# A change to a kernel

A Trainium2 kernel in raw Bass. Each change is traced through the code before it is run; then its result is given, and at the end why.

## The inputs

From the reference program:

~~~python
D_MODEL = 2048
BATCH = 1
SEQ = 512
DEPTH = 1
DEC_BATCH = 8
DEC_SEQ = 8
PAST_LEN = 2048
PAGE_SIZE = 128
A_WINDOWS = (128, 512, 2048)
A_DILATIONS = (1, 4, 16)
A_GROUPS = 3
A_HEADS = 8
A_HEAD_DIM = 128
A_WIDTH = A_HEADS * A_HEAD_DIM
A_QBLOCK = 128
ATT_SCALE = A_HEAD_DIM ** -0.5
SSM_D_INNER = D_MODEL
SSM_HEAD_DIM = 64
SSM_HEADS = SSM_D_INNER // SSM_HEAD_DIM
SSM_GROUPS = 8
SSM_D_STATE = 128
SSM_CONV_W = 4
SSM_CHUNK = 128
SSM_CONV_DIM = SSM_D_INNER + 2 * SSM_GROUPS * SSM_D_STATE
QKV_WIDTH = A_GROUPS * A_WIDTH
IN_SPLITS = (QKV_WIDTH, QKV_WIDTH, QKV_WIDTH, A_WIDTH, SSM_D_INNER, SSM_CONV_DIM, SSM_HEADS, D_MODEL, D_MODEL)
IN_WIDTH = sum(IN_SPLITS)
NORM_EPS = 1e-6
kernel_name = "hybrid_dilated_attn_ssd_step"
_drawn_inputs = setup_inputs
def setup_inputs(seed: int = 0) -> dict:
    key = jax.random.key(seed)
    ks = jax.random.split(key, 24)
    f32 = jnp.float32
    def nrm(k, shape, s):
        return jax.random.normal(k, shape, f32) * s
    wb = [min(w, PAST_LEN) for w in A_WINDOWS]
    kv_shape = lambda n: (DEPTH, DEC_BATCH, n, 2, A_HEADS, A_HEAD_DIM)
    dt0 = jnp.exp(jax.random.uniform(ks[15], (DEPTH, SSM_HEADS), f32, np.log(1e-3), np.log(1e-1)))
    return {
        "x_prompt": nrm(ks[0], (BATCH, SEQ, D_MODEL), 1.0),
        "x_sample": nrm(ks[1], (DEC_BATCH, DEC_SEQ, D_MODEL), 1.0),
        "cache_a_w128": nrm(ks[2], kv_shape(wb[0]), 1.0),
        "cache_a_w512": nrm(ks[3], kv_shape(wb[1]), 1.0),
        "cache_a_w2048": nrm(ks[4], kv_shape(wb[2]), 1.0),
        "state_conv": nrm(ks[5], (DEPTH, DEC_BATCH, SSM_CONV_W - 1, SSM_CONV_DIM), 1.0),
        "state_ssm": nrm(ks[6], (DEPTH, DEC_BATCH, SSM_HEADS, SSM_HEAD_DIM, SSM_D_STATE), 0.1),
        "c_prompt": nrm(ks[7], (BATCH, D_MODEL), 1.0),
        "c_sample": nrm(ks[8], (DEC_BATCH, D_MODEL), 1.0),
        "w_ada": nrm(ks[9], (DEPTH, D_MODEL, 3 * D_MODEL), 0.2 * D_MODEL ** -0.5),
        "b_ada": nrm(ks[10], (DEPTH, 3 * D_MODEL), 0.01),
        "g_pre": 1.0 + nrm(ks[11], (DEPTH, D_MODEL), 0.05),
        "g_post": 1.0 + nrm(ks[12], (DEPTH, D_MODEL), 0.05),
        "w_in": nrm(ks[13], (DEPTH, D_MODEL, IN_WIDTH), D_MODEL ** -0.5),
        "conv_w": nrm(ks[14], (DEPTH, SSM_CONV_W, SSM_CONV_DIM), SSM_CONV_W ** -0.5),
        "conv_b": nrm(ks[16], (DEPTH, SSM_CONV_DIM), 0.01),
        "dt_bias": dt0 + jnp.log(-jnp.expm1(-dt0)),
        "a_log": jnp.log(jax.random.uniform(ks[17], (DEPTH, SSM_HEADS), f32, 1.0, 16.0)),
        "d_skip": 1.0 + nrm(ks[18], (DEPTH, SSM_HEADS), 0.05),
        "g_ssm": 1.0 + nrm(ks[19], (DEPTH, SSM_D_INNER), 0.05),
        "w_o_a": nrm(ks[20], (DEPTH, A_WIDTH, D_MODEL), A_WIDTH ** -0.5),
        "w_o_b": nrm(ks[21], (DEPTH, SSM_D_INNER, D_MODEL), SSM_D_INNER ** -0.5),
        "w_o": nrm(ks[22], (DEPTH, D_MODEL, D_MODEL), D_MODEL ** -0.5),
    }
def setup_inputs(seed=0):
    import zlib
    import numpy as np
    out = dict(_drawn_inputs(seed))
    spreads = {}
    factors = {'g_post': 8.0, 'conv_b': 3.402, 'd_skip': 8.0, 'g_ssm': 8.0, 'w_o_a': 4.46}
    for name, (base, spread) in spreads.items():
        noise = np.random.default_rng([zlib.crc32(name.encode()), seed]).standard_normal(out[name].shape)
        drawn = base * np.exp(spread * noise) if base else spread * noise
        out[name] = __import__('jax').numpy.asarray(drawn.astype(out[name].dtype))
    for name, factor in factors.items():
        out[name] = (out[name] * factor).astype(out[name].dtype)
    return out
~~~

## The kernel

This version passes the check below. Parts that the changes do not touch are left out, as marked.

~~~python
from contextlib import ExitStack
import concourse.bass as bass
from concourse import mybir
F32 = mybir.dt.float32
F32R = mybir.dt.float32r
ACT = mybir.ActivationFunctionType
ALU = mybir.AluOpType
AX = mybir.AxisListType.X
ds = bass.ds
P = 128
D = 2048
KT = D // P
SEQ = 512
NB = 8
NT = 8
SAMP = NB * NT
TOK = SEQ + SAMP
NSEQ = 1 + NB
GROUPS = ((128, 1), (512, 4), (2048, 16))
H = 8
E = 128
AW = H * E
# ... lines 23 to 28 left out
SH = 32
# ... lines 30 to 33 left out
HALF = TOK // 2
# ... lines 35 to 40 left out
def shape_constants():
# ... lines 42 to 59 left out
    causal = (i[:, None] <= i[None, :]).astype(np.float32)
# ... lines 61 to 67 left out
class Mem:
    def __init__(self, nc, ctx):
        self.nc, self.ctx = nc, ctx
        self.sems = []
# ... lines 72 to 75 left out
    def sem(self, name):
# ... lines 77 to 79 left out
        self.sems.append(self.nc.alloc_semaphore(name=name))
# ... lines 81 to 88 left out
UNITS = ([("q", g, h) for g in (2, 1, 0) for h in range(H)]
# ... lines 90 to 97 left out
A0, B0, O0 = NU1, NU1 + KT, NU1 + 2 * KT
UNITS += [(kind, 0, n) for kind in "ABO" for n in range(KT)]
NU = len(UNITS)
KINDS = [kind for kind, _, _ in UNITS]
# ... lines 102 to 104 left out
KA = AW // P
# ... lines 106 to 112 left out
SLOT_OF = {entry: NADA + i if i else EARLY for i, entry in enumerate(STREAM)}
ENTRY = {s: entry for entry, s in SLOT_OF.items()}
ENTRY.update({s: ("a", n) for n, s in enumerate(ADA_SLOT)})
SLOT, BEFORE, LOADS = [], [], []
# ... lines 117 to 134 left out
def unit_cols(u):
# ... lines 136 to 144 left out
    if kind == "t":
        return COL_DT, SH
    if kind == "r":
        return COL_R + n * P, P
# ... lines 149 to 155 stand in the diff
LAST_DMAS = [{"q": 1, "k": 2, "v": 2}.get(kind, 0) for kind in KINDS]
HEAD_OUT = [16 * sum(HEAD_DMAS[:u + 1]) for u in range(NU)]
LAST_OUT = [16 * sum(LAST_DMAS[:u + 1]) for u in range(NU)]
DCHUNKS = [(s, c) for s in range(NSETS) for c in range(4)]
# ... lines 160 to 171 left out
NEWS0 = VALS0 + grain_half(NGR) + 1
NEWV0 = NEWS0 + 11
FOLD0 = NEWV0 + 9
SORDER = [(4, SEQ, SAMP)] + [(c, c * P, P) for c in range(4)]
# ... lines 176 to 182 stand in the diff
        o = half - BASE[g]
        if g == SG - 1 and o > 8:
            o = 8 + (o - 8) // 2 if o % 2 == 0 else -1
        if 0 <= o <= LAST_O:
            found.append((g, o))
    return found
def phase_all(nc, A, S):
    with ExitStack() as ctx:
        m = Mem(nc, ctx)
        ident, vec = m.sb("ident_sb", [P, P]), m.sb("vec", [P, 240])
        act = m.sb("act", [P, 2 * KT, TOK], F32R)
        raw = m.sb("w_raw", [P, 3, KT, P])
        wh = m.sb("w_hi", [P, 2, KT, P], F32R)
        wl = m.sb("w_lo", [P, 2, KT, P], F32R)
        ev = m.sb("ev", [P, 2, TOK])
        fold = m.sb("fold", [P, SAMP])
        small = m.sb("small", [P, 40])
        causal, ones = m.sb("causal_sb", [P, P]), m.sb("ones_m", [P, P])
        side = m.sb("side", [P, 18432])
        acc = [m.ps(f"acc{i}", (P, 2, 512)) for i in range(2)]
        ps_t, ps_w, ps_s = m.ps("ps_t"), m.ps("ps_w"), m.ps("ps_s", (P, 1024))
        hH, hL = act[:, 0:KT, :], act[:, KT:2 * KT, :]
        oH, oL = act[:, 0:KA, :], act[:, KA:KT, :]
        yraw = side[:, 0:KA * TOK].rearrange("p (k t) -> p k t", t=TOK)
# ... lines 207 to 217 stand in the diff
                return oH[:, k, sl], oL[:, k, sl]
            if kind == "B":
                return y_high(k)[:, sl], y_low(k)[:, sl]
            return hH[:, k, sl], hL[:, k, sl]
        def depth(u):
            return KA if KINDS[u] == "A" else KT
# ... lines 224 to 226 left out
        x = side[:, 0:5 * D].rearrange("p (t d) -> p t d", t=5)
        sq = side[:, 5 * D:6 * D]
# ... lines 229 to 234 left out
        part = side[:, 15456:15712].rearrange("p (a n) -> p a n", a=2)
# ... lines 236 to 302 left out
        def hT_loads(g, k):
            return sum(1 for gg in range(g + 1) for kk in range(4) if (gg, kk) <= (g, k) and hT_buf(gg, kk) == hT_buf(g, k))
        def h0T(g, k):
            i = hT_buf(g, k)
            return (xa_free if g == SG - 1 else spare)[:, 512 + 512 * i:1024 + 512 * i] if i else side[:, 7936:8448]
        X, Y, Z = (ps_t, ps_w), ps_s[:, 0:512], ps_s[:, 512:1024]
        outs = [side[:, D * t:D * (t + 1)] for t in range(5)]
# ... lines 310 to 319 stand in the diff
        w_in, ra_in = sems("w_in0", "w_in1", "w_in2"), sems("ra_in0", "ra_in1", "ra_in2")
        c_act, c_t, v_t, set_up, pool_set = sems("c_act", "c_t", "v_t", "set_up", "pool_set")
        part_c, part_t = sems("part_c", "part_t")
        ada_used, sq_done, root_done, rstd_done, x_scaled = sems("ada_used", "sq_done", "root_done", "rstd_done", "x_scaled")
        mod_done, h_t, h_m, h_f, a_in, a_hi, a_lo = *sems("mod_done", "h_t", "h_m", "h_f"), sems("a_in0", "a_in1", "a_in2", "a_in3"), *sems("a_hi", "a_lo")
        gate_d, gate_out = sems("gate_d", "gate_out")
        hi, lo, used, evac = sems("hi_done", "lo_done", "mm_done", "evac_done")
        stored = sems("stored0", "stored1")
        tok_t, tok_c, tok_out = sems("tok_t", "tok_c", "tok_out")
        smp_t, smp_c, smp_out = sems("smp_t", "smp_c", "smp_out")
        q_in, d_in, n_in, nq_in = sems("q_in0", "q_in1"), sems("d_in0", "d_in1"), *sems("n_in", "nq_in")
        d_mul, d_sum, n_mul, n_sum = sems("d_mul", "d_sum", "n_mul", "n_sum")
        sm_m, sm_x, sm_e, sm_w = sems("sm_m", "sm_x", "sm_e", "sm_w")
        o_add, fold_t, zd_in, os_g, os_out = sems("o_add", "fold_t", "zd_in", "os_g", "os_out")
        qk_in, va_in, za_in, oa_out = sems("qk_in", "va_in", "za_in", "oa_out")
        at_sc, at_m, at_x, at_e, at_i, at_pt, at_pc, at_o, at_on, at_ot, at_g = sems(
            "at_sc", "at_m", "at_x", "at_e", "at_i", "at_pt", "at_pc", "at_o", "at_on", "at_ot", "at_g")
        copied = m.sem("copied")
        dt_d, dt_a, dt_t, dt_c, cs_out = sems("dt_d", "dt_a", "dt_t", "dt_c", "cs_out")
        st_in, ev_s, cv, xa_s = sems("st_in", "ev_s", "cv", "xa_s")
        sel_t, sel_c, conv_out, tt, xd, bt = sems("sel_t", "sel_c", "conv_out", "tt", "xd", "bt")
        csr_in, dd, d4, de, el, e4 = sems("csr_in0", "csr_in1"), *sems("dd", "d4", "de", "el", "e4")
        cb_t, cb_m, md, cs, xe, yt, stt, yd, sd = sems("cb_t", "cb_m", "md", "cs", "xe", "yt", "stt", "yd", "sd")
        hT_in, h0_in = sems("hT_in0", "hT_in1", "hT_in2"), sems("h0_in0", "h0_in1")
        bm, sn_m, sn_t, sn_a, s_out = sems("bm", "sn_m", "sn_t", "sn_a", "s_out")
        st_t, st_c, p_out = sems("st_t", "st_c", "p_out")
# ... lines 346 to 352 stand in the diff
        outp = [A["p_kv128"][0, 0], A["p_kv512"][0, 0], A["p_kv2048"][0, 0]]
        def step_of(half, offset):
            j = half - ATT0 - offset
            return (j // (4 * PACE), j % (4 * PACE) // PACE) if 0 <= j < 4 * H * PACE and j % PACE == 0 else None
# ... lines 357 to 366 stand in the diff
            elif KINDS[u] == "B":
                eng.wait_ge(mr_d, 2 * (u - B0) + 1)
            else:
                eng.wait_ge(evac, EVACS[u])
        @block.sync
        def _(sp):
            def slot_free(s):
# ... lines 374 to 377 left out
                if kind == "u":
                    sp.wait_ge(lo, n + 1)
                    if KINDS[n] == "A":
                        sp.wait_ge(ma_d, n - A0 + 1)
# ... lines 382 to 386 left out
            def weights(u):
# ... lines 388 to 392 left out
                elif kind == "A":
                    sp.dma_start(slot[:, 0:KA * P], A["w_o_a_t"][n]).then_inc(w_in[SLOT[s]], 16)
# ... lines 395 to 405 left out
            for name in ("b_ada", "g_pre", "g_ssm", "conv_b"):
                src = A[name].rearrange("a (r p) -> (a r) p", p=P)
# ... lines 408 to 548 left out
            def carried(g, k):
                older = [(gg, kk) for gg in range(g + 1) for kk in range(4) if (gg, kk) < (g, k) and hT_buf(gg, kk) == hT_buf(g, k)]
# ... lines 551 to 595 left out
            def out_loads(half):
# ... lines 597 to 602 left out
                if half == 2 * A0 - 3:
                    sp.wait_ge(used, A0)
# ... lines 605 to 610 left out
                if half == 2 * A0 + 29:
# ... lines 612 to 615 left out
                    for k in range(KA, KT):
                        y_rows(k)
                for n in range(KT):
                    if half == 2 * (B0 + n) - 1:
                        sp.wait_ge(used, B0)
                        sp.wait_ge(stored[(A0 + n) % 2], 16 * STORES[(A0 + n) % 2][A0 + n])
                        sp.wait_ge(yn, 2 * SG)
                        after(sp, mr_d, 2 * (n - 2) + 1)
# ... lines 624 to 630 stand in the diff
                    for b in range(NB):
                        sp.dma_start(gateS[b * NT:(b + 1) * NT, :], S["gate"][b + 1:b + 2, :].to_broadcast((NT, D))).then_inc(fin_in, 16)
            def seen(u):
                lag = 8 if u < BLOCK0 else 6 if u < A0 + 2 else 2 if u < A0 + 4 else 4
                return max(0, 2 * min(u, NGATE + 2) - 4, 2 * u - lag)
            for u in range(NU + 4):
                if 0 < u < NU:
# ... lines 638 to 640 left out
                if u == 1:
                    sp.wait_ge(h_t, KT)
                    sp.wait_ge(c_act, 1)
                    sp.dma_start(bgate, A["b_ada"][0:1, 2 * D:3 * D].to_broadcast((NSEQ, D))).then_inc(const_in, 16)
# ... lines 645 to 657 left out
                    out_loads(half)
            sp.wait_ge(gg_d, 2)
            sp.dma_start(xT[3], A["x_prompt"][0, 3 * P:4 * P, :]).then_inc(c_in, 16)
            sp.dma_start(xT[4][0:SAMP, :], A["x_sample"].rearrange("b t d -> (b t) d")).then_inc(c_in, 16)
# ... lines 662 to 675 stand in the diff
        @block.gpsimd
        def _(pool):
            nc.gpsimd.memset(eps, EPS).then_inc(pool_set, 1)
            nc.gpsimd.memset(ones[:, :], 1.0).then_inc(pool_set, 1)
            pieces = [(gi, row, n, b) for b in range(NB) for gi, row, n in
                      [(2, 204 * i, 204) for i in range(10)] + [(1, 168 * i, 168) for i in range(3)] + [(0, 0, 120)]]
            def copy(gi, row, n, b):
                src = cache[gi][b:b + 1, NT + row:NT + row + n, :, :, :].rearrange("b s k h e -> (b s k h e)")
                dst = newbuf[gi][b:b + 1, row:row + n, :, :, :].rearrange("b s k h e -> (b s k h e)")
                pool.dma_start(dst.rearrange("(q x) -> q x", q=16), src.rearrange("(q x) -> q x", q=16)).then_inc(copied, 16)
            def ssm(g, o):
                if o == 4:
# ... lines 688 to 691 left out
                    nc.gpsimd.tensor_tensor(Bm, Bt[0:SAMP, 0, :].unsqueeze(1).broadcast_to((SAMP, NB, P)),
                                            owner.unsqueeze(2).broadcast_to((SAMP, NB, P)), ALU.mult).then_inc(bm, 1)
# ... lines 694 to 704 left out
            def weights_low(u):
                cols = unit_cols(u)[1]
# ... lines 707 to 732 left out
        def _(act_e):
# ... lines 734 to 752 left out
            def high(u):
                s, cols, kt = SLOT_OF["u", u], unit_cols(u)[1], depth(u)
                act_e.wait_ge(w_in[SLOT[s]], 16 * (LOADS[s]))
                if u >= 2:
                    act_e.wait_ge(used, u - 1)
                nc.scalar.activation(wh[:, u % 2, 0:kt, 0:cols], raw[:, SLOT[s], 0:kt, 0:cols], ACT.Copy).then_inc(hi, 1)
            def store_rows(u):
# ... lines 760 to 768 left out
                if kind == "v":
                    cols = slice(gi * AW + h * E, gi * AW + (h + 1) * E)
# ... lines 771 to 840 left out
            def softmax(half):
                if half == VALS0 - 1:
                    for t in range(NT):
# ... lines 844 to 846 left out
                        nc.scalar.activation(sc[:, t, :, :], sc[:, t, :, :], ACT.Exp, bias=dst8[:, 0, t:t + 1], scale=SCALE,
                                             accum_out=dst8[:, 2, t:t + 1]).then_inc(sm_e, 1)
                if half == NEWS0 + 8:
                    act_e.wait_ge(sm_x, 3)
                    nc.scalar.activation(fin[:, 9, :], fin[:, 9, :], ACT.Exp, scale=SCALE).then_inc(sm_e, 1)
                    for t in range(NT):
                        act_e.wait_ge(sm_e, NT + 1 + t)
                        nc.scalar.activation(snf[:, t, :], snf[:, t, :], ACT.Exp, bias=fin[:, 3, t:t + 1], scale=SCALE,
                                             accum_out=fin[:, 2, t:t + 1]).then_inc(sm_e, 1)
# ... lines 856 to 863 left out
            def ssm(g, o):
# ... lines 865 to 897 left out
                if o == 17:
                    act_e.wait_ge(st_t, g + 1)
                    nc.scalar.activation(Sout, Y[:, 0:2 * P].rearrange("p (j n) -> p j n", j=2), ACT.Copy).then_inc(st_c, 1)
# ... lines 901 to 903 left out
                    nc.scalar.activation(ysq, yT, ACT.Square).then_inc(ysq_d, 1)
# ... lines 905 to 909 left out
                if o == 20:
                    act_e.wait_ge(yr, 2 * g + 2)
                    for j in range(2):
                        nc.scalar.activation(ysq[:, j, :], yT[:, j, :], ACT.Copy, scale=vec[:, 64 + 2 * g + j:65 + 2 * g + j]).then_inc(yn, 1)
            def split_oa():
                act_e.wait_ge(used, A0)
                for k in range(KA):
                    if k == 4:
                        high(A0 + 1)
                    act_e.wait_ge(a_in[k % 4], 16 * (k // 4 + 1))
                    src = xa2[:, 0, k, :] if k < 4 else oL[:, k, :].bitcast(F32)
                    nc.scalar.activation(oH[:, k, :], src, ACT.Copy).then_inc(a_hi, 1)
            def split_y(k):
                act_e.wait_ge(a_in[k % 4], 16 * (k // 4 + 3))
                if k >= KA:
# ... lines 925 to 942 stand in the diff
                split_h(k)
            high(1)
            for u in range(NU):
                if u == A0:
                    split_oa()
                if u and u - 1 in HEAD_ROWS:
# ... lines 949 to 958 stand in the diff
                dt_part(2 * u)
                for g, o in ssm_steps(2 * u):
                    ssm(g, o)
                for k in range(KA):
                    if u == A0 + 2 + k:
                        split_y(k)
# ... lines 965 to 972 stand in the diff
                    store_samples(u - 1)
                attention(2 * u + 1)
                softmax(2 * u + 1)
# ... lines 976 to 989 stand in the diff
        @block.tensor
        def _(pe):
            ps_h = [a[:, :, :].rearrange("p a n -> p (a n)") for a in acc]
            pe.wait_ge(c_act, 1)
            for k in range(KT):
                mm = nc.tensor.transpose(ps_t[:, k * NSEQ:(k + 1) * NSEQ], cact[:, k * P:(k + 1) * P], ident[0:NSEQ, 0:NSEQ])
            mm.then_inc(c_t, 1)
            pe.wait_ge(set_up, 2)
            def vectors():
                pe.wait_ge(v_in, 80)
                nc.tensor.transpose(ps_w[:, 0:112], vrows, ident[0:112, 0:112])
                nc.tensor.transpose(ps_w[:, 128:256], cwrows, ident[:, :]).then_inc(v_t, 1)
            def partial_sums(src, n):
                for k in range(KT):
                    q = 32 * (k % 4)
                    mm = nc.tensor.matmul(ps_s[q:q + 32, (n % 2) * 512:(n % 2) * 512 + P], c32[:, k, :], raw[:, SLOT[src], k, :],
                                          start=(k < 4), stop=(k >= KT - 4))
                mm.then_inc(ada_used, 1)
            def both_halves(u, k):
                c, cols, last = u % 2, unit_cols(u)[1], depth(u) - 1
                if u == 0 and k == 0:
                    pe.wait_ge(lo, 1)
                pe.wait_ge(a_lo, FIRST_LOW[u] + k + 1)
                for part in range(2):
                    out = acc[c][0:cols, part, 0:HALF]
                    high, low = operand(u, k, slice(part * HALF, (part + 1) * HALF))
                    nc.tensor.matmul(out, wh[:, c, k, 0:cols], high, start=(k == 0), stop=False)
                    nc.tensor.matmul(out, wh[:, c, k, 0:cols], low, start=False, stop=False)
                    mm = nc.tensor.matmul(out, wl[:, c, k, 0:cols], high, start=False, stop=(k == last))
# ... lines 1019 to 1032 left out
            def columns(k):
                if k:
                    pe.wait_ge(h_f, k)
                for t in range(5):
                    n = P if t < 4 else SAMP
                    mm = nc.tensor.transpose(ps_h[1][:, t * P:t * P + n], x[0:n, t, k * P:(k + 1) * P], ident[0:n, 0:n])
# ... lines 1039 to 1054 left out
            for k in range(KT - 3, KT):
                mm = both_halves(0, k)
            mm.then_inc(used, 1)
# ... lines 1058 to 1063 left out
            def gate_rows(n):
                pe.wait_ge(part_c, NADA + n + 1)
                if n:
                    pe.wait_ge(gate_d, n)
# ... lines 1068 to 1077 stand in the diff
                            mm = both_halves(u, k)
                        mm.then_inc(used, 1)
                    return
                out = acc[c][0:cols, half, 0:HALF]
                for k in range(kt):
                    high, low = operand(u, k, slice(half * HALF, (half + 1) * HALF))
                    nc.tensor.matmul(out, wh[:, c, k, 0:cols], high, start=(k == 0), stop=False)
                    nc.tensor.matmul(out, wh[:, c, k, 0:cols], low, start=False, stop=False)
                    mm = nc.tensor.matmul(out, wl[:, c, k, 0:cols], high, start=False, stop=(k == kt - 1))
                if half == 1:
                    mm.then_inc(used, 1)
            def token_rows(u):
                n = HEAD_ROWS.index(u)
                pe.wait_ge(evac, EVACS[u])
                pe.wait_ge(smp_c, sum(1 for v in LAST_ROWS if v < u))
                for t in range(4):
                    mm = nc.tensor.transpose(ps_t[:, t * P:(t + 1) * P], ev[:, u % 2, t * P:(t + 1) * P], ident[:, :])
                mm.then_inc(tok_t, 1)
            def sample_rows(u):
                pe.wait_ge(evac, EVACS[u])
                if u:
                    pe.wait_ge(smp_c, sum(1 for v in LAST_ROWS if v < u))
                if u in HEAD_ROWS:
                    pe.wait_ge(tok_c, HEAD_ROWS.index(u) + 1)
                nc.tensor.transpose(ps_t[0:SAMP, 0:P], ev[:, u % 2, SEQ:TOK], ident[:, :]).then_inc(smp_t, 1)
            def attention(half):
# ... lines 1104 to 1123 left out
                if at := step_of(half, 2):
                    n = 4 * at[0] + at[1]
                    pe.wait_ge(at_e, n + 1)
                    for y in range(6):
                        mm = nc.tensor.transpose(ps_s[:, y * P:(y + 1) * P], prow[:, y * P:(y + 1) * P], ident[:, :])
# ... lines 1129 to 1141 left out
            def fold_halves():
                pe.wait_ge(o_add, 5)
                for t in range(NT):
                    mm = nc.tensor.matmul(ps_t[:, t * SAMP:(t + 1) * SAMP], og[:, 0, t, :], fold[:, :], start=True, stop=True)
                mm.then_inc(fold_t, 1)
            def dt_columns():
                pe.wait_ge(dt_d, 5)
                pe.wait_ge(at_pc, 4 * H)
                for c, t0, n in SORDER:
                    mm = nc.tensor.transpose(Y[0:n, c * SH:(c + 1) * SH], dtv[:, t0:t0 + n], ident[0:SH, 0:SH])
                for c, t0, n in SORDER:
                    mm = nc.tensor.transpose(Z[0:n, c * SH:(c + 1) * SH], csv[:, t0:t0 + n], ident[0:SH, 0:SH])
                mm.then_inc(dt_t, 1)
            def columns_of(g, i):
# ... lines 1156 to 1163 left out
                for q in range(3):
                    mm = nc.tensor.transpose(X[i % 2][0:n, q * P:(q + 1) * P], xa[:, q, t0:t0 + n], ident[:, :])
# ... lines 1166 to 1175 left out
            def outputs(g, i):
# ... lines 1177 to 1188 left out
                for h in range(4):
                    out = Y[64 * (h % 2):64 * (h % 2) + 64, (h // 2) * P:(h // 2) * P + n]
                    mm = nc.tensor.matmul(out, xdt[0:n, i, h, :], dec[0:n, h, 0:n], start=True, stop=(i < 2))
                    if i >= 2:
                        mm = nc.tensor.matmul(out, St[:, h * 64:(h + 1) * 64], Cs[:, h, :], start=False, stop=True)
                if i:
                    j, half = (i - 1) // 2, (i - 1) % 2
                    pe.wait_ge(rc, 4 * g + i)
                    mm = nc.tensor.matmul(Y[:, 2 * P + j * SAMP + half * 32:2 * P + j * SAMP + half * 32 + 32], carry,
                                          ident[:, :].rearrange("p (b c) -> p b c", c=32)[:, :, 24:32], start=True, stop=True)
                if i < 4:
                    pe.wait_ge(hT_in[hT_buf(g, i)], 16 * hT_loads(g, i))
                    for b4 in range(4):
                        last = SEQ + (4 * (i % 2) + b4 + 1) * NT
                        mm = nc.tensor.matmul(Y[32 * b4:32 * b4 + 32, 3 * P:4 * P], xa[:, 3, last - 32:last],
# ... lines 1204 to 1224 left out
            def ssm(g, o):
                if o == 2:
# ... lines 1227 to 1231 left out
                    for q in range(4):
                        mm = nc.tensor.transpose(X[1][0:27, q * P:(q + 1) * P], sel[:, q, :], ident[:, :])
                    mm.then_inc(sel_t, 1)
# ... lines 1235 to 1243 left out
                if o == 17:
# ... lines 1245 to 1247 left out
                    for j in range(2):
                        mm = nc.tensor.transpose(Y[:, j * P:(j + 1) * P], St[:, j * P:(j + 1) * P], ident[:, :])
                    mm.then_inc(st_t, 1)
                if o == 18:
                    pe.wait_ge(ysq_d, g + 1)
                    pe.wait_ge(st_c, g + 1)
                    pe.wait_ge(sn_a, 4 * g + 4)
                    pe.wait_ge(pool_set, 2)
                    for half, bank in enumerate((Y, Z)):
                        for j in range(2):
# ... lines 1258 to 1273 stand in the diff
                if u and u - 1 in HEAD_ROWS:
                    token_rows(u - 1)
                attention(2 * u)
                if 2 <= u <= NGATE + 1:
# ... lines 1278 to 1288 left out
                    gate(u - 1)
                if u == FOLD0 // 2:
                    pe.wait_ge(smp_c, len(LAST_ROWS))
# ... lines 1292 to 1300 stand in the diff
            STT, TC = nc.vector.scalar_tensor_tensor, nc.vector.tensor_copy
            dve.wait_ge(c_t, 1)
            nc.vector.memset(side[:, 14944:15456], 0.0).then_inc(set_up, 1)
            dve.wait_ge(set_up, 1)
            nc.vector.tensor_copy(c32[:, :, 0:NSEQ], ps_t[:, 0:KT * NSEQ].rearrange("p (k s) -> p k s", s=NSEQ)).then_inc(set_up, 1)
            TT(pick, ident[:, 0:NSEQ], ident[:, 32:32 + NSEQ], ALU.add).then_inc(set_up, 1)
            for q in (2, 3):
                dve.wait_ge(set_up, q + 1)
                TT(pick, pick, ident[:, 32 * q:32 * q + NSEQ], ALU.add).then_inc(set_up, 1)
            TT(fold[:, :], ident[:, 0:SAMP], ident[:, SAMP:P], ALU.add).then_inc(set_up, 1)
            dve.wait_ge(v_t, 1)
            TC(vec[:, 0:112], ps_w[:, 0:112]).then_inc(set_up, 1)
            TC(vec[:, 112:240], ps_w[:, 128:256]).then_inc(set_up, 1)
            dve.wait_ge(set_up, 8)
            TS(b1, vec[:, KT:2 * KT], 1.0, None, ALU.add).then_inc(set_up, 1)
            dve.wait_ge(set_up, 9)
            def partials(n):
# ... lines 1318 to 1320 left out
                nc.vector.tensor_copy(part[:, n % 2, :], ps_s[:, (n % 2) * 512:(n % 2) * 512 + P]).then_inc(part_c, 1)
            def modulate(n):
                k = n // 2
                dve.wait_ge(part_t, n + 1)
                src = (ps_t, ps_w)[n % 2][:, 0:NSEQ]
                if n % 2 == 0:
                    TS(mod[:, k, 0:NSEQ], src, vec[:, k:k + 1], None, ALU.add).then_inc(mod_done, 1)
                else:
                    TS(mod[:, k, NSEQ:2 * NSEQ], src, b1[:, k:k + 1], vec[:, 48 + k:49 + k], ALU.add, ALU.mult).then_inc(mod_done, 1)
            def low(k):
# ... lines 1331 to 1639 left out
            def ssm(g, o):
# ... lines 1641 to 1673 left out
                if o == 19:
# ... lines 1675 to 1677 left out
                    TT(yT, yT, rst.unsqueeze(1).broadcast_to((P, 2, TOK)), ALU.mult).then_inc(yr, 1)
            def gate_a(n):
# ... lines 1680 to 1682 left out
                dve.wait_ge(used, u + 1)
                dve.wait_ge(ra_in[SLOT[s]], 16 * sum(1 for v in range(A0, u + 1) if SLOT[SLOT_OF["u", v]] == SLOT[s]))
# ... lines 1685 to 1688 left out
            def gate_b(n):
                u = B0 + n
                c = u % 2
                dve.wait_ge(used, u + 1)
                dve.wait_ge(mr_in[n % 2], 32 * (n // 2 + 1))
                if n < 2:
                    dve.wait_ge(stored[c], 16 * STORES[c][A0 + KT - 2 + n])
                else:
                    dve.wait_ge(mr_d, 2 * n - 2)
                TT(ev[:, c, :].rearrange("p (a n) -> p a n", a=2), acc[c][:, :, 0:HALF],
                   rbs[:, n % KA, :].rearrange("p (a n) -> p a n", a=2), ALU.mult).then_inc(mr_d, 1)
                dve.wait_ge(mr_d, 2 * n + 1)
# ... lines 1701 to 1707 stand in the diff
                TT(oL[:, k, :], src, oH[:, k, :].bitcast(F32), ALU.subtract).then_inc(a_lo, 1)
            def low_y(k):
# ... lines 1710 to 1724 stand in the diff
            for half in range(2 * NU):
                u = half // 2
                if half % 2 == 0 and u:
                    if KINDS[u - 1] == "A":
                        gate_a(u - 1 - A0)
                    if KINDS[u - 1] == "B":
                        gate_b(u - 1 - B0)
                if u == A0 and half % 2 == 0:
                    for k in range(KA):
# ... lines 1734 to 1752 left out
                if half % 2 and KINDS[u - 1] == "x":
# ... lines 1754 to 1757 left out
                if half % 2:
                    for k in range(KA):
                        if u == A0 + 2 + k:
                            low_y(k)
# ... lines 1762 to 1793 stand in the diff
         "d_skip", "g_ssm")
OUTS = (("y_prompt", (1, SEQ, D)), ("y_sample", (NB, NT, D)),
        ("p_kv128", (1, 1, 128, 2, H, E)), ("p_kv512", (1, 1, 512, 2, H, E)), ("p_kv2048", (1, 1, 512, 2, H, E)),
        ("p_conv", (1, 1, CW - 1, CONV)), ("p_ssm", (1, 1, SH, 64, 128)),
        ("s_kv128", (1, NB, 128, 2, H, E)), ("s_kv512", (1, NB, 512, 2, H, E)), ("s_kv2048", (1, NB, 2048, 2, H, E)),
        ("s_conv", (1, NB, CW - 1, CONV)), ("s_ssm", (1, NB, SH, 64, 128)))
def build(nc, A):
    S = {"gate": nc.dram_tensor("gate", (NSEQ, D), F32).ap(),
         "projT": nc.dram_tensor("projT", (INW, TOK), F32).ap(),
         "csT": nc.dram_tensor("csT", (SH, TOK), F32).ap(),
         "ynT": nc.dram_tensor("ynT", (D, TOK), F32).ap(),
# ... lines 1805 to 1809 left out
def layouts(inputs):
    import numpy as np
    def tiles(w):
        k, n = w.shape
        return np.ascontiguousarray(w.reshape(k // P, P, n // P, P).transpose(2, 1, 0, 3)).reshape(n // P, P, (k // P) * P)
    w = inputs["w_in"][0]
    out = {"w_ada_t": tiles(inputs["w_ada"][0]),
           "w_in_t": tiles(np.concatenate([w[:, :COL_DT], w[:, COL_R:]], axis=1)),
           "w_dt_t": np.ascontiguousarray(w[:, COL_DT:COL_R].reshape(KT, P, SH).transpose(1, 0, 2)).reshape(P, KT * SH)}
    caches = [inputs["cache_a_w128"][0], inputs["cache_a_w512"][0], inputs["cache_a_w2048"][0]]
    keys = np.empty((NSETS, 4, P, 16 * E), np.float32)
    vals = np.empty((NSETS, 4, P, 32 * 64), np.float32)
    for s, (gi, cls, _) in enumerate(SETS):
        d = GROUPS[gi][1]
        rows = caches[gi][:, cls:cls + (P - 1) * d + 1:d]
# ... lines 1825 to 1832 stand in the diff
    states = inputs["state_ssm"][0].reshape(2, 4, SG, 2, 2, 64, P)
    out["state_t"] = np.ascontiguousarray(states.transpose(2, 3, 0, 6, 1, 4, 5)).reshape(SG, 4, P, 4 * P)
    return out
def kernel(**inputs):
    import numpy as np
# ... lines 1838 to 1840 left out
    arrays, A = {}, {}
    for name in NAMES:
        arrays[f"in_{name}"] = np.ascontiguousarray(inputs[name])
# ... lines 1844 to 1847 left out
    for name, a in arrays.items():
        A[name[3:]] = nc.dram_tensor(name, a.shape, mybir.dt.from_np(a.dtype), kind="ExternalInput").ap()
    for name, shape in OUTS:
        A[name] = nc.dram_tensor(f"out_{name}", shape, F32, kind="ExternalOutput").ap()
# ... lines 1852 to 1854 left out
~~~

## The check

Each version is built for the chip and then run in the instruction-level simulator with its race detector on. The run must end, and the outputs must be finite and agree with the reference within bounds. A version can fail by a data race, a semaphore race, a deadlock, NaN or inf, wrong values, a read of memory that it has not written, or a refusal by the build. The simulator fills memory that was never written with NaN and refuses most reads of bytes that still belong to an earlier tile.

## Change 1, to the kernel above

~~~diff
--- before.py
+++ after.py
@@ -149,7 +149,7 @@
     return n * P, P
 STORED = [kind in "qkzrA" for kind in KINDS]
 STORES = [[sum(1 for v in range(u + 1) if v % 2 == c and STORED[v]) for u in range(NU)] for c in range(2)]
-EVACS = [sum(1 for v in range(u + 1) if KINDS[v] not in "AB") for u in range(NU)]
+EVACS = [sum(1 for v in range(u + 1) if KINDS[v] not in "ABO") for u in range(NU)]
 HEAD_ROWS = [u for u, kind in enumerate(KINDS) if kind in "kv"]
 LAST_ROWS = [u for u, kind in enumerate(KINDS) if kind in "qkv"]
 HEAD_DMAS = [{"k": 1, "v": 2}.get(kind, 0) for kind in KINDS]
@@ -176,7 +176,9 @@
 BASE = [2 * (UNIT["x", g, 3] + 1) for g in range(SG)]
 LAST_O = 21
 SPLIT_OA, SPLIT_Y, SPLIT_M = KT, KT + KA, 2 * KT + KA
-FIRST_LOW = {0: 0, A0: SPLIT_OA, B0: SPLIT_Y, O0: SPLIT_M}
+FIRST_LOW = {0: 0, A0: SPLIT_OA, B0: SPLIT_Y}
+LAST_B = [k for j in range(KA) for k in (KA + j, j)]
+OG = 4
 def ssm_steps(half):
     found = []
     for g in range(SG):
@@ -207,11 +209,20 @@
         rbs = side[:, KA * TOK:2 * KA * TOK].rearrange("p (k t) -> p k t", t=TOK)
         mix = side[:, 9216:18432].rearrange("p (k t) -> p k t", t=TOK)
         def y_high(k):
-            return act[:, KT + k if k < KA else k - KA, :]
+            return act[:, KT + 2 * k if k < KA else 2 * (k - KA), :]
         def y_low(k):
-            return act[:, KT + KA + k if k < KA else k, :]
+            return act[:, KT + 2 * k + 1 if k < KA else 2 * (k - KA) + 1, :]
         def y_raw(k):
             return y_low(k).bitcast(F32) if k < KA else yraw[:, k - KA, :]
+        def m_tile(n):
+            row = 2 * (n % KA) + KT * (n // KA)
+            return act[:, row:row + 2, :].rearrange("p a t -> p (a t)")
+        def m_high(n):
+            return m_tile(n)[:, 0:TOK]
+        def m_low(n):
+            return m_tile(n)[:, TOK + SAMP:2 * TOK]
+        def m_sample(n):
+            return m_tile(n)[:, SEQ:TOK + SAMP]
         def operand(u, k, sl):
             kind = KINDS[u]
             if kind == "A":
@@ -310,10 +321,13 @@
         gpost, gateP, gateS = (side[:, D * i:D * (i + 1)] for i in (5, 6, 7))
         xT = ([raw[:, i, :, :].rearrange("p k n -> p (k n)") for i in range(3)]
               + [side[:, 16384:18432], gpost])
-        osq = fold
         fstat = small[:, 0:15].rearrange("p (t a) -> p t a", a=3)
-        fsum = vec[:, 0:5 * KT].rearrange("p (t a) -> p t a", a=KT)
-        junk = causal
+        fsum = vec[:, 0:5 * OG].rearrange("p (t a) -> p t a", a=OG)
+        o_stage, junk = ev[:, 0, 0:512], ev[:, 1, 0:512]
+        o_banks = [ps_t[:, :], ps_w[:, :], Y, Z, acc[1][:, 0, :], acc[1][:, 1, :]]
+        s_banks = [acc[0][:, 0, :], acc[0][:, 1, :]]
+        def o_bank(g, t):
+            return o_banks[(4 * g + t) % 6] if t < 4 else s_banks[g % 2][0:SAMP, :]
         def sems(*names):
             return [m.sem(n) for n in names]
         c_in, v_in, x_in, const_in = sems("c_in", "v_in", "x_in", "const_in")
@@ -346,7 +360,7 @@
         yz, ysq_d, ss_t, rt, yr, yn, y_out = sems("yz", "ysq_d", "ss_t", "rt", "yr", "yn", "y_out")
         ma_d, mr_in, mr_d = m.sem("ma_d"), sems("mr_in0", "mr_in1"), m.sem("mr_d")
         rc = m.sem("rc")
-        o_t, o_c, fin_in, gg_d, f_sum, f_s, f_p, f_d, f_out = sems("o_t", "o_c", "fin_in", "gg_d", "f_sum", "f_s", "f_p", "f_d", "f_out")
+        o_t, o_s, o_f, o_c, y_free, fin_in, gg_d, f_sum, f_s, f_p, f_d, f_out = sems("o_t", "o_s", "o_f", "o_c", "y_free", "fin_in", "gg_d", "f_sum", "f_s", "f_p", "f_d", "f_out")
         block = ctx.enter_context(nc.Block())
         cache = [A["cache_a_w128"][0], A["cache_a_w512"][0], A["cache_a_w2048"][0]]
         newbuf = [A["s_kv128"][0], A["s_kv512"][0], A["s_kv2048"][0]]
@@ -357,10 +371,6 @@
         def after(eng, sem, n):
             if n > 0:
                 eng.wait_ge(sem, n)
-        def out_bank(v, t):
-            if v % 2 == 0:
-                return ps_s[0:P if t < 4 else SAMP, t * P:(t + 1) * P]
-            return ps_t[:, t * P:(t + 1) * P] if t < 4 else ps_w[0:SAMP, 0:P]
         def free_bank(eng, u):
             if KINDS[u] == "A":
                 eng.wait_ge(ma_d, u - A0 + 1)
@@ -624,7 +634,7 @@
                         sp.dma_start(mix[:, n, :], S["maT"][n * P:(n + 1) * P, :]).then_inc(mr_in[n % 2], 16)
                         sp.dma_start(rbs[:, n % KA, :], S["projT"][COL_R + D + n * P:COL_R + D + (n + 1) * P, :]).then_inc(mr_in[n % 2], 16)
                 if half == 2 * O0 + 1:
-                    sp.wait_ge(a_lo, SPLIT_M + KT)
+                    sp.wait_ge(a_lo, SPLIT_M + 2 * KT)
                     sp.wait_ge(gate_out, 16)
                     sp.dma_start(gpost, A["g_post"][0:1, :].to_broadcast((P, D))).then_inc(fin_in, 16)
                     sp.dma_start(gateP, S["gate"][0:1, :].to_broadcast((P, D))).then_inc(fin_in, 16)
@@ -662,14 +672,18 @@
             sp.wait_ge(lo, NU)
             for t in range(3):
                 sp.dma_start(xT[t], A["x_prompt"][0, t * P:(t + 1) * P, :]).then_inc(x_in, 16)
-            for t in (0, 1, 2, 4, 3):
+            for t in (0, 1, 2, 4):
                 if t < 4:
                     sp.wait_ge(f_d, t + 1)
                     sp.dma_start(A["y_prompt"][0, t * P:(t + 1) * P, :], outs[t]).then_inc(f_out, 16)
                 else:
                     sp.wait_ge(f_p, 1)
                     sp.dma_start(A["y_sample"].rearrange("b t d -> (b t) d"), outs[4][0:SAMP, :]).then_inc(f_out, 16)
-            sp.wait_ge(f_out, 5 * 16)
+            for part in range(2):
+                cols = slice(part * D // 2, (part + 1) * D // 2)
+                sp.wait_ge(f_d, 4 + part)
+                sp.dma_start(A["y_prompt"][0, 3 * P:4 * P, cols], outs[3][:, cols]).then_inc(f_out, 16)
+            sp.wait_ge(f_out, 6 * 16)
             sp.wait_ge(conv_out, SG * 6 * 16)
             sp.wait_ge(s_out, SG * 32)
             sp.wait_ge(p_out, SG * 32)
@@ -925,18 +939,19 @@
                     act_e.wait_ge(used, B0)
                 nc.scalar.activation(y_high(k), y_raw(k), ACT.Copy).then_inc(a_hi, 1)
             def split_m(n):
-                act_e.wait_ge(used, O0)
+                act_e.wait_ge(y_free, 2 * (n % KA) + 2)
                 act_e.wait_ge(mr_d, 2 * n + 2)
-                nc.scalar.activation(hH[:, n, :], mix[:, n, :], ACT.Copy).then_inc(a_hi, 1)
-            def squares(v):
-                act_e.wait_ge(o_c, 2 * v + 2)
-                if v == 0:
-                    act_e.wait_ge(f_sum, 1)
-                for t in range(5):
-                    n = P if t < 4 else SAMP
-                    if 5 * v + t:
-                        act_e.wait_ge(sq_done, 5 + 5 * v + t)
-                    nc.scalar.activation(junk[0:n, :], out_bank(v, t), ACT.Square, accum_out=fsum[0:n, t, v:v + 1]).then_inc(sq_done, 1)
+                nc.scalar.activation(m_high(n), mix[:, n, :], ACT.Copy).then_inc(a_hi, 1)
+            def sample_out(g):
+                act_e.wait_ge(o_t, 4 * g + 1)
+                after(act_e, o_f, g)
+                nc.scalar.activation(o_stage, s_banks[g % 2], ACT.Copy).then_inc(o_s, 1)
+            def squares(g, t):
+                n = P if t < 4 else SAMP
+                act_e.wait_ge(f_sum, 1)
+                act_e.wait_ge(sq_done, 5 + 5 * g + t)
+                act_e.wait_ge(o_c, 5 * g + t + 1)
+                nc.scalar.activation(junk[0:n, :], o_bank(g, t), ACT.Square, accum_out=fsum[0:n, t, g:g + 1]).then_inc(sq_done, 1)
             for k in range(KT):
                 if k == 0:
                     high(0)
@@ -949,10 +964,12 @@
                     store_rows(u - 1)
                 if KINDS[u - 1] == "A":
                     store_a(u - 1 - A0)
+                if u == O0 - 1:
+                    for n in range(KA):
+                        split_m(n)
                 if u == O0:
-                    for n in range(KT):
-                        if n == 6:
-                            high(O0 + 1)
+                    high(O0 + 1)
+                    for n in range(KA, KT):
                         split_m(n)
                 attention(2 * u)
                 softmax(2 * u)
@@ -965,8 +982,13 @@
                 if u == B0:
                     for k in range(KA, KT):
                         split_y(k)
-                if KINDS[u] not in "AB":
+                if KINDS[u] not in "ABO":
                     store_unit(u)
+                group = (u - O0) // 4 if u >= O0 and (u - O0) % 4 == 3 else -1
+                if group >= 0:
+                    sample_out(group)
+                    squares(group, 0)
+                    squares(group, 1)
                 if u + 2 < NU and u + 1 not in (A0, O0):
                     high(u + 2)
                 if u and u - 1 in LAST_ROWS:
@@ -976,14 +998,13 @@
                 dt_part(2 * u + 1)
                 for g, o in ssm_steps(2 * u + 1):
                     ssm(g, o)
-                if u >= O0 + 2:
-                    squares(u - O0 - 2)
-            squares(KT - 2)
-            squares(KT - 1)
+                if group >= 0:
+                    for t in (2, 3, 4):
+                        squares(group, t)
             act_e.wait_ge(f_sum, 2)
             nc.scalar.activation(fstat[:, :, 1], fstat[:, :, 0], ACT.Sqrt, bias=eps, scale=1.0 / D).then_inc(root_done, 1)
             act_e.wait_ge(rstd_done, 3)
-            act_e.wait_ge(o_c, 2 * KT)
+            act_e.wait_ge(o_c, 5 * OG)
             nc.scalar.activation(outs[4][0:SAMP, :], outs[4][0:SAMP, :], ACT.Copy, scale=fstat[0:SAMP, 4, 2:3]).then_inc(f_s, 1)
             act_e.wait_ge(tok_out, HEAD_OUT[NU - 1])
             act_e.wait_ge(smp_out, LAST_OUT[NU - 1])
@@ -1068,10 +1089,19 @@
                 nc.tensor.matmul(ps_w[0:NSEQ, 0:P], pick, part[:, n % 2, :], start=True, stop=True).then_inc(part_t, 1)
             def multiply(u, half):
                 c, cols, kt = u % 2, unit_cols(u)[1], depth(u)
+                if KINDS[u] == "O":
+                    out_steps(u, half)
+                    return
                 if half == 0:
                     pe.wait_ge(lo, u + 1)
                     if u >= 2:
                         free_bank(pe, u - 2)
+                if u == O0 - 1:
+                    if half == 0:
+                        last_b()
+                    else:
+                        pe.sem_inc(used, 1)
+                    return
                 if u in FIRST_LOW:
                     if half == 0:
                         for k in range(kt):
@@ -1258,16 +1288,56 @@
                             mm = nc.tensor.matmul(bank[:, 0:HALF], ones[:, :], ysq[:, j, half * HALF:(half + 1) * HALF],
                                                   start=(j == 0), stop=(j == 1))
                     mm.then_inc(ss_t, 1)
-            def back(v):
-                u = O0 + v
-                pe.wait_ge(evac, EVACS[u])
-                if v >= 2:
-                    pe.wait_ge(o_c, 2 * (v - 1))
-                    pe.wait_ge(sq_done, 5 + 5 * (v - 1))
-                for t in range(5):
-                    n = P if t < 4 else SAMP
-                    mm = nc.tensor.transpose(out_bank(v, t), ev[:, u % 2, t * P:t * P + n], ident[:, :])
-                mm.then_inc(o_t, 1)
+            def last_b():
+                u = O0 - 1
+                c = u % 2
+                for k in LAST_B:
+                    for part in range(2):
+                        out = acc[c][:, part, 0:HALF]
+                        high, low = operand(u, k, slice(part * HALF, (part + 1) * HALF))
+                        nc.tensor.matmul(out, wh[:, c, k, :], high, start=(k == LAST_B[0]), stop=False)
+                        nc.tensor.matmul(out, wh[:, c, k, :], low, start=False, stop=False)
+                        mm = nc.tensor.matmul(out, wl[:, c, k, :], high, start=False, stop=(k == LAST_B[-1]))
+                    mm.then_inc(y_free, 1)
+            def fold_samples(g):
+                pe.wait_ge(o_s, g + 1)
+                nc.tensor.matmul(o_bank(g, 4), fold[:, :], o_stage, start=True, stop=True).then_inc(o_f, 1)
+            def out_steps(u, half):
+                g, quad = (u - O0) // 4, (u - O0) % 4
+                if half == 0:
+                    pe.wait_ge(lo, u + 1)
+                for kk in (2 * half, 2 * half + 1):
+                    k = 4 * quad + kk
+                    whk = wh[:, u % 2, 4 * kk:4 * kk + 4, :].rearrange("p a n -> p (a n)")
+                    wlk = wl[:, u % 2, 4 * kk:4 * kk + 4, :].rearrange("p a n -> p (a n)")
+                    if g == 0:
+                        pe.wait_ge(a_lo, SPLIT_M + 2 * k + 2)
+                    if k == 0 and g == 0:
+                        pe.wait_ge(mr_d, 2 * (KT - 2) + 1)
+                    if k == 0 and g == 1:
+                        pe.wait_ge(mr_d, 2 * KT)
+                    if k == 0 and g >= 2:
+                        pe.wait_ge(sq_done, 5 + 5 * (g - 1))
+                    nc.tensor.matmul(s_banks[g % 2], m_sample(k), whk, start=(k == 0), stop=False)
+                    mm = nc.tensor.matmul(s_banks[g % 2], m_sample(k), wlk, start=False, stop=(k == KT - 1))
+                    if k == KT - 1:
+                        mm.then_inc(o_t, 1)
+                    for t in range(4):
+                        out, tok = o_bank(g, t), slice(t * P, (t + 1) * P)
+                        older = 4 * g + t - 6
+                        if k == 0 and older >= 0:
+                            pe.wait_ge(sq_done, 5 + 5 * (older // 4) + older % 4 + 1)
+                        nc.tensor.matmul(out, m_high(k)[:, tok], whk, start=(k == 0), stop=False)
+                        nc.tensor.matmul(out, m_low(k)[:, tok], whk, start=False, stop=False)
+                        mm = nc.tensor.matmul(out, m_high(k)[:, tok], wlk, start=False, stop=(k == KT - 1))
+                        if k == KT - 1 and t < 3:
+                            mm.then_inc(o_t, 1)
+                    if k == 0 and g:
+                        fold_samples(g - 1)
+                if half == 1:
+                    mm.then_inc(used, 1)
+                if u == NU - 1 and half == 1:
+                    fold_samples(g)
             for u in range(NU):
                 if u:
                     multiply(u, 0)
@@ -1292,9 +1362,6 @@
                     fold_halves()
                 if u == BLOCK0 + 4:
                     dt_columns()
-                if u > O0:
-                    back(u - 1 - O0)
-            back(KT - 1)
         @block.vector
         def _(dve):
             TT, TS, TR = nc.vector.tensor_tensor, nc.vector.tensor_scalar, nc.vector.tensor_reduce
@@ -1701,7 +1768,9 @@
                 TT(mix[:, n, :], mix[:, n, :], ev[:, c, :], ALU.add).then_inc(mr_d, 1)
             def low_m(n):
                 dve.wait_ge(a_hi, SPLIT_M + n + 1)
-                TT(hL[:, n, :], mix[:, n, :], hH[:, n, :].bitcast(F32), ALU.subtract).then_inc(a_lo, 1)
+                high = m_high(n).bitcast(F32)
+                TT(m_sample(n)[:, SAMP:2 * SAMP], mix[:, n, SEQ:TOK], high[:, SEQ:TOK], ALU.subtract).then_inc(a_lo, 1)
+                TT(m_low(n), mix[:, n, 0:SEQ], high[:, 0:SEQ], ALU.subtract).then_inc(a_lo, 1)
             def low_oa(k):
                 dve.wait_ge(a_hi, SPLIT_OA + k + 1)
                 src = xa2[:, 0, k, :] if k < 4 else oL[:, k, :].bitcast(F32)
@@ -1710,15 +1779,17 @@
                 dve.wait_ge(a_hi, SPLIT_Y + k + 1)
                 TT(y_low(k), y_raw(k), y_high(k).bitcast(F32), ALU.subtract).then_inc(a_lo, 1)
             outP = side[:, 0:4 * D].rearrange("p (t d) -> p t d", t=4)
-            def copy_out(v):
-                dve.wait_ge(o_t, v + 1)
-                cols = slice(v * P, (v + 1) * P)
-                src, smp = (ps_t[:, :], ps_w[0:SAMP, 0:P]) if v % 2 else (ps_s[:, 0:512], ps_s[0:SAMP, 512:640])
-                if v == 0:
-                    dve.wait_ge(gg_d, 2)
-                TT(outP[:, :, cols], src.rearrange("p (t c) -> p t c", t=4), gateP[:, cols].unsqueeze(1).broadcast_to((P, 4, P)),
-                   ALU.mult).then_inc(o_c, 1)
-                TT(outs[4][0:SAMP, cols], smp, gateS[0:SAMP, cols], ALU.mult).then_inc(o_c, 1)
+            def gated_out(g):
+                cols = slice(512 * g, 512 * g + 512)
+                dve.wait_ge(gg_d, 2)
+                for t in range(4):
+                    if t < 3:
+                        dve.wait_ge(o_t, 4 * g + t + 2)
+                    else:
+                        dve.wait_ge(used, O0 + 4 * g + 4)
+                    TT(outP[:, t, cols], o_bank(g, t), gateP[:, cols], ALU.mult).then_inc(o_c, 1)
+                dve.wait_ge(o_f, g + 1)
+                TT(outs[4][0:SAMP, cols], o_bank(g, 4), gateS[0:SAMP, cols], ALU.mult).then_inc(o_c, 1)
             grains = {}
             for n in range(NGR):
                 grains.setdefault(grain_half(n), []).append(n)
@@ -1762,32 +1833,34 @@
                 if half == 2 * B0:
                     for k in range(KA, KT):
                         low_y(k)
+                if half == 2 * O0 - 2:
+                    for n in range(KA):
+                        low_m(n)
                 if half == 2 * O0:
-                    for n in range(KT):
+                    for n in range(KA, KT):
                         low_m(n)
                 if half == 2 * O0 + 2:
-                    dve.wait_ge(a_lo, SPLIT_M + KT)
+                    dve.wait_ge(a_lo, SPLIT_M + 2 * KT)
                     nc.vector.memset(fsum, 0.0).then_inc(f_sum, 1)
-                if half % 2 == 0 and u - 2 >= O0:
-                    copy_out(u - 2 - O0)
                 if half == 2 * O0 + 3:
                     dve.wait_ge(fin_in, 16 * (2 + NB))
                     TT(gateP, gateP, gpost, ALU.mult).then_inc(gg_d, 1)
                     TT(gateS[0:SAMP, :], gateS[0:SAMP, :], gpost[0:SAMP, :], ALU.mult).then_inc(gg_d, 1)
-            copy_out(KT - 2)
-            copy_out(KT - 1)
-            dve.wait_ge(sq_done, 5 + 5 * KT)
+                if u >= O0 and (u - O0) % 4 == 3 and half % 2:
+                    gated_out((u - O0) // 4)
+            dve.wait_ge(sq_done, 5 + 5 * OG)
             TR(fstat[:, :, 0], fsum, AX, ALU.add).then_inc(f_sum, 1)
             dve.wait_ge(root_done, 3)
             nc.vector.reciprocal(fstat[:, :, 2], fstat[:, :, 1]).then_inc(rstd_done, 1)
             dve.wait_ge(rstd_done, 3)
-            dve.wait_ge(o_c, 2 * KT)
-            for t in range(4):
-                if t == 0:
-                    dve.wait_ge(x_in, 128)
-                if t == 3:
-                    dve.wait_ge(c_in, 80)
+            dve.wait_ge(o_c, 5 * OG)
+            dve.wait_ge(x_in, 128)
+            for t in range(3):
                 STT(outs[t], outs[t], fstat[:, t, 2:3], xT[t], ALU.mult, ALU.add).then_inc(f_d, 1)
+            dve.wait_ge(c_in, 80)
+            for piece in range(2):
+                cols = slice(piece * D // 2, (piece + 1) * D // 2)
+                STT(outs[3][:, cols], outs[3][:, cols], fstat[:, 3, 2:3], xT[3][:, cols], ALU.mult, ALU.add).then_inc(f_d, 1)
 NORM_ORDER = [[], [], [], [], [], [0, 1], [2, 3], [4, 5], [6, 7], [8], [9], [10], [11], [12], [13], [14]]
 NAMES = ("x_prompt", "x_sample", "cache_a_w128", "cache_a_w512", "cache_a_w2048", "state_ssm",
          "c_prompt", "c_sample", "b_ada", "g_pre", "g_post", "conv_w", "conv_b", "dt_bias", "a_log",
@@ -1825,8 +1898,9 @@
         keys[s] = rows[:, :, 0].reshape(NB, 2, 4, 16, H, E).transpose(2, 1, 0, 4, 3, 5).reshape(4, P, 16 * E)
         vals[s] = rows[:, :, 1].reshape(NB, 2, 64, H, 4, 32).transpose(4, 1, 0, 3, 5, 2).reshape(4, P, 32 * 64)
     out["keys_t"], out["vals_t"] = keys, vals
-    for name in ("w_o_a", "w_o_b", "w_o"):
+    for name in ("w_o_a", "w_o_b"):
         out[name + "_t"] = tiles(inputs[name][0])
+    out["w_o_t"] = np.ascontiguousarray(inputs["w_o"][0].reshape(4, 4, P, OG, 512).transpose(3, 0, 2, 1, 4)).reshape(KT, P, 4 * 512)
     order = [[conv_tile(g, q) for q in range(4)] for g in range(SG)]
     rows = inputs["state_conv"][0].reshape(NB, CW - 1, CONV // P, P)[:, :, order]
     out["state_conv_t"] = np.ascontiguousarray(rows.transpose(2, 4, 3, 0, 1)).reshape(SG, P, 4 * NB * (CW - 1))
~~~

### Trace

1. Hunks in order.
   - EVACS drops "O" units.
   - FIRST_LOW loses O0. LAST_B and OG=4 are new.
   - `y_high`/`y_low` interleave over rows of `act`. `m_tile`, `m_high`, `m_low` and `m_sample` are new views of `act`.
   - `osq` goes and `fsum` shrinks to 5x4. `o_stage` and `junk` become halves of `ev`. `o_banks` and `s_banks` name all eight PSUM banks.
   - Semaphores o_s, o_f and y_free are added, and `out_bank` is removed.
   - SP waits for a_lo at SPLIT_M + 2 * KT instead of SPLIT_M + KT and stores the last prompt tile in two pieces.
   - ACT: `split_m` waits on y_free, `sample_out` is new, `squares` goes per bank.
   - PE: `multiply` diverts O units to `out_steps` and unit O0-1 to `last_b`, with `pe.sem_inc(used, 1)`. `back` goes.
   - DVE: `low_m` does two subtractions, `gated_out` replaces `copy_out`, the tail is split.
   - The host relays `w_o`.

2. Layout of m. KA=8, TOK=576, SAMP=64. `m_tile(n)` is 1152 elements: high 0:576, sample low 576:640, prompt low 640:1152. `m_sample` = 512:640, which is sample high then sample low, 128 columns. `low_m` writes `m_sample(n)[:, 64:128]` from `mix[:, n, 512:576]`, and `m_low` has 512 columns. Every byte of m that `out_steps` reads has a writer, either `split_m` or `low_m`. The shapes agree.

3. Are y rows overwritten before their last read? m tile 0 is rows 0,1, which is y tile 8. Tile 7 is rows 14,15, y tile 15. Tile 8 is rows 16,17, y tile 0. LAST_B is 8,0,9,1,...,15,7, each with `mm.then_inc(y_free, 1)`. `split_m(n)` waits `2 * (n % KA) + 2`: 2 for n=0, 16 for n=7, 2 for n=8. Tile 8+j frees at count 2j+1 and tile j at 2j+2. The skill's TensorE page says matmuls complete in program order, so earlier B units are done as well. The y_free wait closes this one.

4. y in-place pairing: `y_raw(k)` for k<8 is `y_low(k)`, rows 17,19,...,31, and highs go to 16,18,...,30. For k>=8 the rows are 0..15, and the printed `act_e.wait_ge(used, B0)` protects oH and oL. These are disjoint.

5. `pe.sem_inc(used, 1)` for unit O0-1 sits on no matmul. The Trainium skill's PSUM page says an increment on a sequencer instruction is not a completion signal. Who trusts `used` >= O0? `gate_b(15)` on DVE does, but `low_m(7)` comes earlier on DVE and waits a_hi of `split_m(7)`, which waited y_free>=16, the last matmul. `high(O0+1)` on ACT also follows `split_m(7)`. Those two consumers are covered indirectly. Whether the increment can overtake the completion increment of unit O0-2 and meet a wait for O0-1 remains a possible semaphore fault. With 96 matmuls between and a 64-deep queue it is physically unlikely.

6. Which `acc` pair does each late unit use? `c = u % 2`, so the parity of O0 matters. O0 = NU1 + 32. The definition of NU1 is left out, but the widths constrain the units: q, k, v give 3 x 24 = 72 tiles, the attention gate 8, the SSM z 16, conv 32, the two D gates 32, total 160. `w_in_t` holds those, and "t" is one more unit with SH columns. If each tile is one unit, NU1 = 161 and O0 = 193, odd. Unit O0-1 = 192 then writes `acc[0]`, and O0-2 = 191 writes `acc[1]`.

7. What does `out_steps(O0, 0)` wait for before its first write? For k=0, g=0: `lo` >= O0+1, `a_lo` >= SPLIT_M+2, and `mr_d` >= 2*(16-2)+1 = 29. It then issues `nc.tensor.matmul(s_banks[g % 2], m_sample(k), whk, start=(k == 0), stop=False)`, with `s_banks[0]` = `acc[0][:, 0, :]`. mr_d = 29 is the first operation of `gate_b(14)`, which reads the accumulator of unit O0-2. By step 6 that is `acc[1]`, not `acc[0]`.

8. When is `acc[0]` of unit 192 read? `gate_b(15)` runs on DVE at half 2*O0 with `TT(ev[:, c, :]..., acc[c][:, :, 0:HALF], ...)` and raises mr_d to 31. DVE order before it is `gate_b(14)` (29, 30), then `low_m(0)` to `low_m(7)` at half 2*O0-2, then `gate_b(15)`. The a_lo value PE needs for k=0 comes from `low_m(0)`, before that read.

9. Does another wait order them? `lo` >= O0+1 comes from `weights_low(O0)`, which follows `high(O0)`, issued at u=O0-2. The k=1 step waits on `low_m(1)`, again earlier. The first wait implying `gate_b(15)` is `mr_d` >= 2*KT at g == 1, or a_lo of n=15 at k=15; both stand after the writes to `s_banks[0]`. So with O0 odd the matmul with start=True and the DVE read of the same bank have no order. PE needs only low_m(0), while DVE still has seven `low_m` calls before reading, so unit 192's first half is overwritten too.

10. The opposite parity, for fairness: with O0 even, `acc[0]` would be freed by 29, and `acc[1]`, first used at g=1 with t=0,1, by 32. The waits fit only that reading. No printed line pads the units to an even count.

11. Other banks: ps_t, ps_w, Y, Z at g=0 have their earlier readers ahead of the B units. Reuse waits for group g: `older = 4*g+t-6`; g=1,t=2 gives older 0, wait sq_done 6, the first square. g=3,t=3 gives 9, group 2 tile 1, wait 5+10+2=17. `squares` follows `gated_out` through o_c, so both readers are done.

12. Sample chain: `sample_out(g)` waits o_t 4g+1, and `fold_samples(g)` waits o_s g+1 and overwrites the same bank after ACT copied it. It comes after k=0 of group g+1, on the other `s_bank`; for g>=2 the wait 5+5(g-1) covers group g-2's squares. The last fold is at NU-1, half 1. ACT's squares 0 and 1 in group g need o_c, and for their tiles DVE's `gated_out` waits for gg_d and o_t, which need no squares of that group; its o_f wait comes after those o_c increments. No cycle appears.

13. Tail: f_d counts 3 then 5, and SP waits 4 and 5; f_out is 4+2 = 6 increments of 16. The host order of `w_o` gives unit 4g+quad, partition p, kk, 512 columns, matching `whk`.

14. Weighing: the fault at the first O matmul depends on the unit count, which the widths put at 161 though the line is unseen. If that holds, the overwrite of `acc[0]` is met on every schedule, ahead of the possible semaphore question in step 5. The forecast is a data race between PE and DVE on `acc[0]`.

Verdict before the run: it fails with a data race (chance of passing: 33 in 100).

### Result

The version failed with a semaphore race.

~~~text
SemaphoreRace: PE (I-27395) increments semaphore 136:mm_done from 192 to 193 and is not ordered after Activation (I-5251)'s wait for it >= 192, which can be met by PE (I-27296) (incremented it to 192) and also by this update: on hardware the wait may pass after either.
~~~

## Trying a fix

Step 5 named this increment and left it open. I-27395 is `pe.sem_inc(used, 1)` raising `mm_done` to 193; I-27296 is the completion of unit O0-2 raising it to 192; I-5251 fits `high(O0)`, which waits for 192. The 193 also fixes O0 as odd, so the overwrite of steps 7 to 9 needs mending too.

~~~diff
--- before.py
+++ after.py
@@ -325,6 +325,6 @@
         fsum = vec[:, 0:5 * OG].rearrange("p (t a) -> p t a", a=OG)
         o_stage, junk = ev[:, 0, 0:512], ev[:, 1, 0:512]
-        o_banks = [ps_t[:, :], ps_w[:, :], Y, Z, acc[1][:, 0, :], acc[1][:, 1, :]]
-        s_banks = [acc[0][:, 0, :], acc[0][:, 1, :]]
+        o_banks = [ps_t[:, :], ps_w[:, :], Y, Z, acc[0][:, 0, :], acc[0][:, 1, :]]
+        s_banks = [acc[1][:, 0, :], acc[1][:, 1, :]]
         def o_bank(g, t):
             return o_banks[(4 * g + t) % 6] if t < 4 else s_banks[g % 2][0:SAMP, :]
@@ -940,5 +940,8 @@
                 nc.scalar.activation(y_high(k), y_raw(k), ACT.Copy).then_inc(a_hi, 1)
             def split_m(n):
-                act_e.wait_ge(y_free, 2 * (n % KA) + 2)
+                if n % KA < KA - 1:
+                    act_e.wait_ge(y_free, 2 * (n % KA) + 2)
+                else:
+                    act_e.wait_ge(used, O0)
                 act_e.wait_ge(mr_d, 2 * n + 2)
                 nc.scalar.activation(m_high(n), mix[:, n, :], ACT.Copy).then_inc(a_hi, 1)
@@ -1100,6 +1103,4 @@
                     if half == 0:
                         last_b()
-                    else:
-                        pe.sem_inc(used, 1)
                     return
                 if u in FIRST_LOW:
@@ -1299,5 +1300,5 @@
                         nc.tensor.matmul(out, wh[:, c, k, :], low, start=False, stop=False)
                         mm = nc.tensor.matmul(out, wl[:, c, k, :], high, start=False, stop=(k == LAST_B[-1]))
-                    mm.then_inc(y_free, 1)
+                    mm.then_inc(used if k == LAST_B[-1] else y_free, 1)
             def fold_samples(g):
                 pe.wait_ge(o_s, g + 1)
~~~

The last matmul of unit O0-1 now carries the `used` increment, in order behind the one that made 192. `y_free` stops at 15, and the two splits that waited for 16 wait for `used` instead. With the banks swapped, count 29 of `mr_d` frees `acc[1]` for group 0 and 32 frees `acc[0]` for group 1. What remains is a further fault in the large rewrite or in left-out lines, which the first failure may have hidden. Chance of passing: 77 in 100.

The patched version passed the check.

The run confirms that no semaphore race is left on `used`; it is a simulator run, and the patched version was not run on a chip. The attached increment cures that fault and gives up nothing: the two splits moved to `used` wait for the same last matmul as before. The bank swap was not run alone, so the pass does not prove that it was needed; the trace's steps 6 to 9 carry that argument.

## Why change 1 failed

An increment that a wait did not count is safe if it is ordered after the wait or after the increments that the wait counted. The bare update had neither. The PSUM page of the Trainium skill says that a sequencer instruction waits only for dispatch of the work before it. Before the change unit O0-1 raised `used` from its own last matmul, and matmuls complete in order.

On a chip an early pass would let `high(O0)` overwrite `wh[:, 1]` under unit 191. With 96 matmuls between and a 64-deep queue that overtaking looks implausible; the pages do not settle it, and it is not run.

The trace in hindsight. Step 5 reached the right line and then set it aside as "physically unlikely". It closed the consumers of `used` >= O0, but the ACT wait for O0-1 was printed too: `act_e.wait_ge(used, u - 1)` in `high(O0)`. The checker asks for order, not for likelihood.

Step 14 then ranked the bank fault "ahead of the possible semaphore question", though in PE order the bare increment stands before the first O matmul.

Step 9 also misnames the first covering wait. `low_m(8)` follows `gate_b(15)` on DVE, so a_lo at k=8 already implies it, before k=15 or g=1. That still comes after the k=0 write.

The bank fault of steps 6 to 9 looks sound: the message fits O0 = 193, and `s_banks` was `acc[0]`, which `gate_b(15)` still reads. No message reports it. The patched version lacks it: group 0 takes its sample bank from `acc[1]`, covered by mr_d 29, and `acc[0]` waits for mr_d 32 at g=1.

To carry over. When a change moves a unit's completion increment from its last matmul to a bare sequencer increment, check every wait on that semaphore for a lower value as well as those for the new one. For a lower value it is enough that the increment is ordered after the wait, or after the increments that the wait counted.
